# A change to a kernel

A Trainium2 kernel in raw Bass. Each change is traced through the code before it is run; then its result is given, and at the end why.

## The inputs

From the reference program:

~~~python
D_MODEL = 2048
BATCH = 1
SEQ = 256
DEPTH = 2
PLE_DIM = 256
POOL_EXPAND = 2
E_POOL = POOL_EXPAND * D_MODEL
POOL_WINDOWS = (2, 4, 8, 16)
N_POOL_GROUPS = len(POOL_WINDOWS)
G_POOL = E_POOL // N_POOL_GROUPS
N_HEADS = D_MODEL // 128
Q_RANK = 512
KV_RANK = 512
NOPE_DIM = 128
ROPE_DIM = 64
V_DIM = 128
QK_DIM = NOPE_DIM + ROPE_DIM
E_MLA = N_HEADS * V_DIM
ROPE_THETA = 10000.0
Q_BLOCK = 128
SM_SCALE = QK_DIM ** -0.5
NEG_INF = -1e30
EPS = 1e-6
N_POOL_LAYERS = (DEPTH + 1) // 2
N_MLA_LAYERS = DEPTH // 2
MLA_IN_DIM = Q_RANK + KV_RANK + ROPE_DIM + E_MLA
DEPTH_2 = 1
MEM_LEN = 256
HEAD_DIM = 64
A_WIDTH = 3 * D_MODEL // 8
A_HEADS = A_WIDTH // HEAD_DIM
A_PATTERNS = ((128, 1), (512, 4), (2048, 16))
B_WIDTH = D_MODEL // 4
B_HEADS = B_WIDTH // HEAD_DIM
BLOCK_Q = 128
C_HEADS = 4
C_VW = 3 * D_MODEL // 8
C_DV = C_VW // C_HEADS
C_DK = C_DV // 2
C_KW = C_HEADS * C_DK
C_GATE_RANK = 16
C_GATE_TAU = 16.0
C_CHUNK = 64
MIX_WIDTH = A_WIDTH + B_WIDTH + C_VW
def setup_inputs(seed=0):
    out = dict(first_inputs(seed))
    for name, value in second_inputs(seed + 1).items():
        if name != "x":
            out[name + "_2"] = value
    return out
def setup_inputs(seed=0):
    import zlib
    import numpy as np
    out = dict(_drawn_inputs(seed))
    spreads = {}
    factors = {'pool_scale': 2.949,
     'mla_q_norm': 4.87,
     'mla_kv_norm': 3.716,
     'ple_norm': 8.0,
     'mem_norm_2': 8.0,
     'f_bias_2': 64.0,
     'c_gate_b_2': 7.554,
     'c_norm_2': 5.779,
     'norm_cross_2': 8.0,
     'conv_b_2': 38.233,
     'norm_ffn_2': 8.0}
    for name, (base, spread) in spreads.items():
        noise = np.random.default_rng([zlib.crc32(name.encode()), seed]).standard_normal(out[name].shape)
        drawn = base * np.exp(spread * noise) if base else spread * noise
        out[name] = __import__('jax').numpy.asarray(drawn.astype(out[name].dtype))
    for name, factor in factors.items():
        out[name] = (out[name] * factor).astype(out[name].dtype)
    return out
~~~

## The kernel

This version passes the check below. Parts that the changes do not touch are left out, as marked.

~~~python
import math
from collections import namedtuple
from contextlib import ExitStack, contextmanager
import numpy as np
import concourse.bass as bass
from concourse import mybir
F32, F32R, I32 = mybir.dt.float32, mybir.dt.float32r, mybir.dt.int32
ACT = mybir.ActivationFunctionType
ALU = mybir.AluOpType
AXX = mybir.AxisListType.X
D = 2048
T = 256
KT = D // 128
NCH = D // 512
# ... lines 15 to 21 left out
A_H, B_H, C_H, C_DK, C_DV = 12, 8, 4, 96, 192
# ... lines 23 to 31 left out
D_FF = 5504
FKT = D_FF // 128
# ... lines 34 to 40 left out
RAW, RING, LEAD = 8, 4, 3
# ... lines 42 to 47 left out
GAIN_TILES = [
# ... lines 49 to 53 left out
GAIN = {name: 128 * t + sum(n for _, n in tile[:k]) for t, tile in enumerate(GAIN_TILES) for k, (name, _) in enumerate(tile)}
# ... lines 55 to 98 left out
    def at(self, name, k=0):
        v = self.n.get(name, 0) + k
        return self.reg * self.per[name] + v if self.reg is not None and self.per.get(name) else v
# ... lines 102 to 113 left out
def units_of(nkt, width=512):
# ... lines 115 to 118 left out
def build(nc, a, out):
# ... lines 120 to 122 left out
    def S(name):
        if name not in sems:
            sems[name] = ctx.enter_context(nc.semaphore(name))
        return sems[name]
    base = (nc.sbuf_base + 63) // 64 * 64
    limit = nc.sbuf_usable_end
    def at(name, off, shape, dt=F32):
        size = int(np.prod(shape[1:])) * 4
        assert base + off + size <= limit, (name, base + off + size - limit)
        return nc.alloc_sbuf_tensor_at(name, shape, dt, offset=base + off)[:]
# ... lines 133 to 144 left out
    junk = fixed("junk", [128, 512])
    sums = fixed("square_sums", [128, 16, 2, 4])
    ms = fixed("mean_square", [128, 16, 2])
    rt = fixed("root", [128, 16, 2])
    rstd = fixed("rstd", [128, 16, 2])
# ... lines 150 to 152 left out
    def arena(name, off, shape, dt=F32):
        return at(name, A0 + off, shape, dt)
    xh = arena("x_hi", 0, [128, KT, T], F32R)
    xl = arena("x_lo", 16384, [128, KT, T], F32R)
# ... lines 157 to 228 left out
    crow, ncrow = junk[0:B_H, 0:256], junk[0:B_H, 256:512]
# ... lines 230 to 233 left out
    cnb = arena("c_norm", Z0 + 4 * Z_W + 4096, [128, C_DV])
    assert 4096 + 9 * 512 <= 3 * A_W * 4 and 4096 + C_DV * 4 <= 3 * A_W * 4
    gq = arena("gla_q_T", 0, [96, C_H, T])
    gk = arena("gla_k_T", 4096, [96, C_H, T])
    ge = [arena(f"gla_decay{n}", o, [96, C_H, T]) for n, o in enumerate((8192, 26624))]
    gqs = [arena(f"gla_q_decayed{n}", o, [96, C_H, T]) for n, o in enumerate((12288, 32768))]
# ... lines 240 to 245 stand in the diff
    fy = arena("ffn_y", 32768, [128, FKT, T])
    fgs = arena("ffn_gate", 109568, [128, 2, 512])
    fvs = arena("ffn_val", 113664, [128, 2, 512])
    fcv = arena("ffn_conv", 117760, [128, 4, T])
    fyl = arena("ffn_y_lo", 32768, [128, FKT, T], F32R)
    fyh = arena("ffn_y_hi", 76800, [128, FKT, T], F32R)
    fgain = arena("final_gain", 0, [128, D])
    fout = arena("final_out", 8192, [128, 2, D])
# ... lines 254 to 278 left out
    def evacuated(eng, linear):
        for back in (2, 1):
            c = CHUNKS_END[linear] - back
            eng.wait_ge(S(f"mm_free{c % 2}"), c // 2 + 2)
# ... lines 283 to 285 left out
    def chunk_out(eng, linear, c, of=4):
        n = CHUNKS_END[linear] - of + c
        eng.wait_ge(S(f"mm_free{n % 2}"), n // 2 + 2)
# ... lines 289 to 296 left out
    vectors = {"pre0": a["pre_norm"][0], "pre1": a["pre_norm"][1], "ple0": a["ple_norm"][0], "ple1": a["ple_norm"][1],
# ... lines 298 to 312 left out
        before = None
# ... lines 314 to 329 left out
    def _(sp):
        t = Tally()
        def unit(src, kts, width):
            slot = t.n.get("unit", 0) % RAW
            sp.wait_ge(S("w_lo"), t.at("unit", 1))
            if t.reg is not None:
                sp.sem_inc(S("units_begun"), 1)
            n = len(kts) * width
            dst = raw[:, slot, 0:n].rearrange("p (k n) -> p k n", n=width)
            sp.dma_start(dst, src).then_inc(S(f"raw_full{slot}"), 16)
            t.add("unit")
        def chunk(w, nkt, col, width=512):
            for kts in units_of(nkt, width):
                unit(w[:, kts[0]:kts[-1] + 1, bass.ds(col, width)], kts, width)
        def load(dst, src, sem):
            sp.dma_start(dst, src).then_inc(S(sem), 16)
        load(ident, a["c_ident"], "ident_in")
        load_gains(sp, (0,), "rows_in0")
        for tt in range(2):
            load(h[:, tt, :], a["x"][0, tt * 128:(tt + 1) * 128, :], "h_in")
        load(band.rearrange("p w n -> p (w n)"), a["c_band"], "band_in")
        with sp.Fori(0, WB) as g, t.loop(g, WB, unit=UNITS_POOL):
            for half in range(2):
                for c in range(2):
                    chunk(w_pool, KT, g * 1024 + (half * E_POOL + c * 512))
# ... lines 355 to 358 left out
        with sp.Fori(0, 2) as g, t.loop(g, 2, unit=32):
            for c in range(2):
                chunk(w_pout, 32, g * 1024 + c * 512)
        def columns(w, col=0):
            with sp.Fori(0, 2) as g, t.loop(g, 2, unit=16):
                for c in range(2):
                    chunk(w, KT, g * 1024 + (c * 512 + col))
        def layer_end(n):
            for c in range(NCH):
# ... lines 368 to 370 left out
        for c in range(7):
            chunk(w_min, KT, c * MIN_W, MIN_W)
        for c in range(6):
            chunk(w_uq, 4, c * 512)
        with sp.Fori(0, 2) as g, t.loop(g, 2, unit=8):
# ... lines 376 to 379 left out
        for c in range(2):
            chunk(w_ckv, KT, c * 512)
        for col, width in Z_FIRST:
            chunk(w_in2, KT, col, width)
        with sp.Fori(0, 2) as g, t.loop(g, 2, unit=16):
            for c in range(2):
                chunk(w_in2, KT, g * 2 * ZW + (c + 4) * ZW, ZW)
        for col, width in Z_LAST:
            chunk(w_in2, KT, col, width)
        chunk(w_out2, KT, 0)
        def forget_rows(dst, heads, ones_row, sums, sem):
            n = heads.stop - heads.start
            load(dst[ones_row:ones_row + 1].rearrange("o h t -> o (h t)"), a["c_ones"][:, 0:n * T], sem)
            load(dst[1 - ones_row:2 - ones_row].rearrange("o h t -> o (h t)"), sums[heads, :], sem)
        sp.wait_ge(S("at_L"), AT["a"] + 8)
        forget_rows(cq2, slice(0, 8), 0, crow, "forget_q")
        sp.wait_ge(S("at_stage"), AT["b"])
        forget_rows(ck2[:, 4:8, :], slice(0, 4), 1, ncrow, "forget_k0")
        sp.wait_ge(S("at_L"), AT["b"])
        forget_rows(ck2[:, 0:4, :], slice(4, 8), 1, ncrow, "forget_k1")
        for c in range(1, NCH):
            chunk(w_out2, KT, c * 512)
        chunk(w_cq, KT, 0)
        for c in range(NCH):
            chunk(w_co, 4, c * 512)
        with sp.Fori(0, 10) as g, t.loop(g, 10, unit=16):
            chunk(w_up, KT, g * 512 + D_FF)
            chunk(w_up, KT, g * 512)
        chunk(w_up, KT, 5120 + D_FF, 384)
        chunk(w_up, KT, 5120, 384)
# ... lines 410 to 419 stand in the diff
        pe.sem_inc(S("w_used"), RING)
        def take_bank():
            b = t.n.get("bank", 0) % 4
            pe.wait_ge(S(f"t_free{b}"), t.at(f"bank{b}", 1))
            t.add("bank")
            t.add(f"bank{b}")
            return b
# ... lines 427 to 445 left out
        def chunk(xhi, xlo, nkt, width=512, ready=None):
            s = t.n.get("chunk", 0) % 2
            pe.wait_ge(S(f"mm_free{s}"), t.at(f"set{s}", 1))
            units = units_of(nkt, width)
            for kts in units:
                slot = t.n.get("unit", 0) % RING
                pe.wait_ge(S("w_lo"), t.at("unit", RAW + 1))
                for n, k in enumerate(kts):
# ... lines 454 to 457 left out
                    for tt in range(2):
                        tok = slice(tt * 128, tt * 128 + 128)
# ... lines 460 to 468 left out
        def first_chunk(src, source_ready=None, width=512, banks_ready=None):
# ... lines 470 to 474 left out
            def ready(k):
                if k % 2 == 0:
                    if k // 2 + 3 < KT // 2:
# ... lines 478 to 484 left out
            chunk(xh, xl, KT, width, ready)
        def linear(src, source_ready=None, banks_ready=None):
            first_chunk(src, source_ready, banks_ready=banks_ready)
            for _ in range(3):
                chunk(xh, xl, KT)
        def columns(xhi=xh, xlo=xl, nkt=KT, turns=2, ready=None, width=512):
# ... lines 491 to 503 left out
        xpose(h, KT)
# ... lines 505 to 539 left out
        columns(yh, yl, 32, ready=lambda k: pe.wait_ge(S("y_lo"), Y_PIECES.index(k) + 1) if k in Y_PIECES else None)
# ... lines 541 to 550 left out
        for tt in range(2):
# ... lines 552 to 572 left out
        def attention(parts, chunks):
            def step(j, head):
# ... lines 575 to 580 left out
                if head(0):
# ... lines 582 to 590 left out
                    pe.sem_inc(S("heads_begun"), 1)
# ... lines 592 to 655 left out
        for tt in range(2):
# ... lines 657 to 660 left out
        for tt in range(2):
# ... lines 662 to 670 left out
        for _, width in Z_LAST:
            chunk(xh, xl, KT, width)
        attention([DILATED, FORGETTING], "z")
        for hd in range(C_H):
# ... lines 675 to 692 left out
        for tt in range(2):
# ... lines 694 to 711 left out
        for hd in range(C_H):
# ... lines 713 to 734 left out
        def up_turn(width, next_width):
            chunk(xh, xl, KT, width)
            gate_out(width)
            chunk(xh, xl, KT, next_width)
            s = t.n["chunk"] % 2
            to_features(fvs, width, s, t.at(f"set{s}", 1))
        with pe.Fori(0, 9) as g, t.loop(g, 9, unit=16, chunk=2, set0=1, set1=1, bank=4, bank0=1, bank1=1, bank2=1, bank3=1):
            up_turn(512, 512)
        up_turn(512, 384)
        chunk(xh, xl, KT, 384)
# ... lines 745 to 752 left out
        for c in range(NCH):
            chunk(fyh, fyl, FKT, ready=None if c else y_ready)
        assert t.n["unit"] == TOTAL_UNITS and t.n["chunk"] == CHUNKS_END["down"], t.n
    @block.scalar
    def _(act):
        t = Tally()
        def hi(k):
            for _ in range(k):
                u = t.n.get("unit", 0)
                if t.reg is not None or u < TOTAL_UNITS:
                    slot = u % RAW
                    full = 16 * (u // RAW + 1)
                    act.wait_ge(S(f"raw_full{slot}"), t.reg * (t.per["unit"] * 16 // RAW) + full if t.reg is not None else full)
                    act.wait_ge(S("w_used"), t.at("unit", 1))
                    act.activation(w_hi[:, u % RING, :], raw[:, slot, :], ACT.Copy).then_inc(S("w_hi"), 1)
                t.add("unit")
        def chunk(units):
            hi(units)
            s = t.n.get("chunk", 0) % 2
            t.add("chunk")
            act.wait_ge(S("w_used"), t.at("unit", RING - LEAD))
            return s
        def skip(units):
            hi(units)
            t.add("chunk")
        def xpose_hi(dst, nkt, g0=None):
            for g in range(nkt // 2):
                act.wait_ge(S("t_full"), t.at("bank", 1))
                bank = TB(t.n["bank"] % 4)
                if g0 is None:
                    last = act.activation(dst[:, 2 * g:2 * g + 2, :].rearrange("p k n -> p (k n)"), bank, ACT.Copy)
                else:
                    for k in range(2):
                        last = act.activation(dst[:, 2 * g + k, :], bank[:, k * 256:k * 256 + 256], ACT.Copy,
                                              scale=gain[:, g0 + 2 * g + k:g0 + 2 * g + k + 1])
                last.then_inc(S("x_hi"), 1)
                t.add("bank")
        def square(src, dst, scale=1.0, width=512):
            if t.n.get("junk"):
                act.wait_ge(S("junk_written"), t.at("junk"))
            act.activation(junk[:, 0:width], src, ACT.Square, scale=scale, accum_out=dst).then_inc(S("junk_written"), 1)
            t.add("junk")
        def squares(src, slot):
            for tt in range(2):
                for c in range(NCH):
                    square(src[:, tt, c * 512:(c + 1) * 512], sums[:, slot, tt, c:c + 1])
            act.wait_ge(S("junk_written"), t.at("junk"))
            act.sem_inc(S(f"sums{slot}"), 1)
        def first_chunk(g0=None, src=None, slot=None, between=None):
            for g in range(KT // 2):
                xpose_hi(xh[:, 2 * g:2 * g + 2, :], 2, None if g0 is None else g0 + 2 * g)
                hi(1)
                if between:
                    between(g)
                if src is not None:
                    c, tt = g // 2, g % 2
                    square(src[:, tt, c * 512:(c + 1) * 512], sums[:, slot, tt, c:c + 1])
            if src is not None:
                act.wait_ge(S("junk_written"), t.at("junk"))
                act.sem_inc(S(f"sums{slot}"), 1)
# ... lines 813 to 815 left out
            act.wait_ge(S("w_used"), t.at("unit", RING - LEAD))
            if src is not None:
                act.wait_ge(S(f"rstd{slot}"), 1)
            return s
        def root(slot):
            act.wait_ge(S(f"mean_square{slot}"), 1)
            act.activation(rt[:, slot, :], ms[:, slot, :], ACT.Sqrt).then_inc(S(f"root{slot}"), 1)
        def read_out(s, dst, func=ACT.Copy, scale=None, width=512):
# ... lines 824 to 830 stand in the diff
            last = act.activation(dst, TB(b)[src], ACT.Copy)
            if more:
                last = act.activation(more[0], TB(b)[src], ACT.Copy, scale=more[1])
            last.then_inc(S(f"t_free{b}"), 1)
            t.add("bank")
        def gain_columns(tiles):
            b = t.n.get("bank", 0) % 4
            act.wait_ge(S("t_full"), t.at("bank", 1))
            for n in tiles:
                r = sum(x for _, x in GAIN_TILES[n])
                last = act.activation(gain[:, n * 128:n * 128 + r], TB(b)[:, n * 128:n * 128 + r], ACT.Copy)
            last.then_inc(S(f"t_free{b}"), 1)
# ... lines 843 to 849 stand in the diff
        act.wait_ge(S("rope_reduced"), 2)
        act.activation(rc_sin, ang, ACT.Sin)
        act.activation(rc_cos, red, ACT.Sin).then_inc(S("rope_tables"), 1)
        act.wait_ge(S("rstd0"), 1)
        with act.Fori(0, WB) as g, t.loop(g, WB, unit=UNITS_POOL, chunk=6, bank=8):
            for c in range(2):
                read_out(chunk(8), lambda tt: ut[:, tt, c * 512:c * 512 + 512], scale=0)
            for c in range(2):
                read_out(chunk(8), lambda tt: sg[:, tt, c * 512:c * 512 + 512], ACT.Silu, scale=0)
                if c == 0:
                    xpose_hi(plh, 8)
            for c in range(2):
                skip(4)
            for c in range(2):
                for k2 in range(2):
                    b = t.n["bank"] % 4
                    act.wait_ge(S("t_full"), t.at("bank", 1))
                    for k in range(2):
                        f = c * 4 + 2 * k2 + k
                        last = act.activation(y32[:, bass.ds(g * 8 + f, 1), :].rearrange("p o n -> p (o n)"),
                                              TB(b)[:, k * 256:k * 256 + 256], ACT.Copy,
                                              scale=gain[:, bass.ds(g * 8 + (GAIN["pool_scale"] + f), 1)])
# ... lines 872 to 875 left out
        for n in range(6):
            k = slice(Y_PIECES[n], Y_PIECES[n + 1])
            act.activation(yh[:, k, :], y32[:, k, :], ACT.Copy).then_inc(S("y_hi"), 1)
        def mixer_chunk(s, slot, c):
            for tt in range(2):
                square(MM(s, tt), sums[:, slot, tt, c:c + 1])
            read_out(s, lambda tt: outt[:, tt, c * 512:(c + 1) * 512])
        def layer_end(n, slot):
            root(slot)
            for c in range(NCH):
                read_out(chunk(1), lambda tt: proj[:, tt, c * 512:(c + 1) * 512])
            for c in range(NCH):
                s = first_chunk(GAIN[f"ple{n}"], h, slot + 1) if c == 0 else chunk(8)
                act.wait_ge(S("gated"), 4 * n + c + 1)
                read_out(s, lambda tt: sig[:, c % 2, tt, :], ACT.Sigmoid, scale=slot + 1)
        xpose_hi(ph, 2)
        for c in range(NCH):
            mixer_chunk(chunk(16), 1, c)
        layer_end(0, 1)
        s = first_chunk(GAIN["pre1"], h, 3)
        def latent(s, tt, c0, c1, col, slot, part):
            square(MM(s, tt)[:, c0:c1], sums[:, slot, tt, part:part + 1], rstd[:, 3, tt:tt + 1], c1 - c0)
            return act.activation(lat[:, tt, col:col + c1 - c0], MM(s, tt)[:, c0:c1], ACT.Copy, scale=rstd[:, 3, tt:tt + 1])
        for tt in range(2):
# ... lines 900 to 903 left out
        for tt in range(2):
# ... lines 905 to 909 left out
        for tt in range(2):
            latent(s, tt, 0, more, 2 * MIN_W, 5, 1)
            act.activation(kpe[:, tt, :], MM(s, tt)[:, more:more + ROPE], ACT.Copy, scale=rstd[:, 3, tt:tt + 1])
            last = act.activation(gm[:, tt, 0:MIN_W - more - ROPE], MM(s, tt)[:, more + ROPE:MIN_W], ACT.Silu, scale=rstd[:, 3, tt:tt + 1])
        last.then_inc(S(f"mm_free{s}"), 1)
        for c in range(4):
# ... lines 916 to 918 left out
            if c == 2:
                hi(2)
                from_bank(kpt, (slice(0, 64), slice(0, 256)))
                xpose_hi(qlh, 4, GAIN["q_norm"])
# ... lines 923 to 926 left out
        for c in range(6):
            read_out(chunk(2), lambda tt: qt[:, tt, c * 512:(c + 1) * 512], scale=4)
            if c == 0:
                xpose_hi(klh, 4, GAIN["kv_norm"])
# ... lines 931 to 933 left out
        def attention(parts):
            def step(j, head):
                if head(3):
                    s, (at, hd) = slot(j, 3), head(3)
                    act.wait_ge(S("at_PT"), t.at("at", j - 2))
                    act.activation(PTS[s].rearrange("p k n -> p (k n)")[:, 0:at.keys0 + 256], TB(s)[:, 0:at.keys0 + 256], ACT.Copy)\
                       .then_inc(S("at_PTE"), 1)
                if head(0):
                    s, (at, hd) = slot(j, 0), head(0)
                    act.wait_ge(S("at_T"), t.at("at", 1 + j))
                    if at is MLA:
                        act.activation(QP[s], ps[0:ROPE, s, 0:256], ACT.Copy)
                    act.activation(QK[s][0:at.d], TB(s)[0:at.d, :].rearrange("p (m n) -> p m n", m=2), ACT.Copy).then_inc(S("at_TE"), 1)
# ... lines 947 to 956 left out
        xpose_hi(ph, 2)
        for c in range(NCH):
            mixer_chunk(chunk(8) if c else first_chunk(), 6, c)
        layer_end(1, 6)
        for c in range(2):
            read_out(chunk(8) if c else first_chunk(GAIN["mem"], memt, 8), lambda tt: kvm[:, tt, c * 512:(c + 1) * 512], scale=8)
        from_bank(relrow, (slice(0, A_H), slice(0, 384)))
# ... lines 964 to 967 left out
        z_out(first_chunk(GAIN["mix"], h, 9), *Z_FIRST[0])
        act.wait_ge(S("rel_out"), 16)
        for hd in range(A_H):
# ... lines 971 to 973 left out
        for n in range(A_H // 2):
            from_bank(relb[:, 2 * n:2 * n + 2, :].rearrange("p h n -> p (h n)"), (slice(0, 128), slice(0, 512)))
            if n % 2:
                hi(1)
        z_out(chunk(5), *Z_FIRST[2])
        act.wait_ge(S("ones_set"), 2)
        from_bank(glt[0:16, :], (slice(0, 16), slice(0, 256)))
        z_out(chunk(8), *Z_FIRST[3])
        t.add("bank", 2)
        hi(3)
# ... lines 984 to 988 left out
        from_bank(crow, (slice(0, B_H), slice(0, 256)), ncrow, -1.0)
# ... lines 990 to 993 left out
        for col, width in Z_LAST:
# ... lines 995 to 997 left out
        for hd in range(C_H):
            act.wait_ge(S("t_full"), t.at("bank", 1))
            b = t.n["bank"] % 4
            act.activation(gq[:, hd, :], TB(b)[0:C_DK, 0:256], ACT.Copy, scale=C_DK ** -0.5)
            act.activation(gk[:, hd, :], TB(b)[0:C_DK, 256:512], ACT.Copy).then_inc(S(f"t_free{b}"), 1)
# ... lines 1003 to 1009 left out
               .then_inc(S("gla_e"), 1)
        for tt in range(2):
            last = act.activation(mix[:, tt, A_W + B_W:D], z[:, tt, Z_RC:Z_RC + C_VW], ACT.Silu)
        last.then_inc(S("rc_silu"), 1)
        t.add("bank", 2 + 1 + 2 * 7)
        def gla_norm(g):
# ... lines 1016 to 1025 stand in the diff
        act.wait_ge(S("gla_o"), 1)
        first_chunk(between=gla_norm)
        for c in range(1, NCH):
            skip(8)
        products(act, "out2")
        read_out(first_chunk(GAIN["cross"], h, 10), lambda tt: cqt[:, tt, :], scale=10)
        attention([CROSS])
        heads_done(act, "end")
        xpose_hi(xh, 4)
        for c in range(NCH):
            skip(2)
        products(act, "co")
        read_out(first_chunk(GAIN["ffn"], h, 11), lambda tt: fgs[:, tt, :], scale=11)
        def silu_conv(width):
            act.wait_ge(S("conv_done"), t.at("conv", 1))
# ... lines 1041 to 1069 stand in the diff
        t = Tally()
        dve.sem_inc(S("w_lo"), RAW)
        for name in ("mm_free0", "mm_free1", "t_free0", "t_free1", "t_free2", "t_free3"):
            dve.sem_inc(S(name), 1)
        dve.sem_inc(S("gated"), 2)
        dve.sem_inc(S("at_done"), 4)
        dve.sem_inc(S("at_PTE"), 4)
        def link(ins):
            ins.then_inc(S("dve_chain"), 1)
            t.add("chain")
            dve.wait_ge(S("dve_chain"), t.at("chain"))
        def lo(k):
            for _ in range(k):
                u = t.n.get("unit", 0)
                if t.reg is not None or u < TOTAL_UNITS:
                    dve.wait_ge(S("w_hi"), t.at("unit", 1))
                    dve.tensor_tensor(w_lo[:, u % RING, :], raw[:, u % RAW, :], w_hi[:, u % RING, :].bitcast(F32), ALU.subtract)\
                       .then_inc(S("w_lo"), 1)
                t.add("unit")
        def chunk(units):
            lo(units)
            s = t.n.get("chunk", 0) % 2
            t.add("chunk")
            dve.wait_ge(S("w_used"), t.at("unit", RING - LEAD))
            return s
        def skip(units):
            lo(units)
            t.add("chunk")
        def xpose_lo(dst, hi_part, nkt, g0=None):
            for g in range(nkt // 2):
                dve.wait_ge(S("x_hi"), t.at("xh", 1))
                b = t.n["bank"] % 4
                if g0 is None:
                    k = slice(2 * g, 2 * g + 2)
                    last = dve.tensor_tensor(dst[:, k, :].rearrange("p k n -> p (k n)"), TB(b),
                                             hi_part[:, k, :].rearrange("p k n -> p (k n)").bitcast(F32), ALU.subtract)
                else:
                    for k in range(2):
                        c = g0 + 2 * g + k
                        last = dve.scalar_tensor_tensor(dst[:, 2 * g + k, :], TB(b)[:, k * 256:k * 256 + 256], gain[:, c:c + 1],
                                                        hi_part[:, 2 * g + k, :].bitcast(F32), ALU.mult, ALU.subtract)
                last.then_inc(S(f"t_free{b}"), 1)
                t.add("bank")
                t.add("xh")
        def first_chunk(g0=None, slot=None, between=None):
            for g in range(KT // 2):
                k = slice(2 * g, 2 * g + 2)
                xpose_lo(xl[:, k, :], xh[:, k, :], 2, None if g0 is None else g0 + 2 * g)
                lo(1)
# ... lines 1119 to 1125 left out
        def mean(slot, width, cols=NCH):
            link(dve.reduce_sum(ms[:, slot, :], sums[:, slot, :, 0:cols], AXX))
            dve.tensor_scalar(ms[:, slot, :], ms[:, slot, :], 1.0 / width, EPS, ALU.mult, ALU.add).then_inc(S(f"mean_square{slot}"), 1)
        def inverse(slot):
            dve.wait_ge(S(f"root{slot}"), 1)
            dve.reciprocal(rstd[:, slot, :], rt[:, slot, :]).then_inc(S(f"rstd{slot}"), 1)
            dve.wait_ge(S(f"rstd{slot}"), 1)
        def norm(slot, width=D):
            dve.wait_ge(S(f"sums{slot}"), 1)
# ... lines 1135 to 1137 left out
        link(dve.tensor_copy(posf, posi))
        for tt in range(2):
            last = dve.tensor_scalar(ang[:, tt, :], freqs, posf[:, tt:tt + 1], None, ALU.mult)
        link(last)
        ROUND = 1.5 * 2.0 ** 23
        PI = float(np.float32(3.1415925))
        link(dve.tensor_scalar(turns_, ang, 1.0 / (2 * math.pi), None, ALU.mult))
        link(dve.tensor_scalar(turns_, turns_, ROUND, ROUND, ALU.add, ALU.subtract))
        link(dve.scalar_tensor_tensor(ang, turns_, -6.28125, ang, ALU.mult, ALU.add))
        link(dve.scalar_tensor_tensor(ang, turns_, -(2 * math.pi - 6.28125), ang, ALU.mult, ALU.add))
        link(dve.tensor_scalar(red, ang, math.pi / 2, math.pi, ALU.add, ALU.is_gt))
        link(dve.tensor_scalar(red, red, -2 * math.pi, math.pi / 2, ALU.mult, ALU.add))
# ... lines 1150 to 1159 stand in the diff
            for c in range(3):
                skip(8)
            xpose_lo(pll, plh, 8)
            skip(8)
            for c in range(2):
                s = chunk(4)
                if c == 0:
                    for k in range(2):
                        dve.wait_ge(S(f"mm_free{k}"), t.reg * 3 + (t.n["chunk"] - 1) // 2 + 1)
                for tt in range(2):
                    last = dve.tensor_tensor(mxs[:, c, tt, :], MM(s, tt), sg[:, tt, c * 512:(c + 1) * 512], ALU.mult)
                last.then_inc(S(f"mm_free{s}"), 1)
            t.add("bank", 4)
        for n in range(6):
            k = slice(Y_PIECES[n], Y_PIECES[n + 1])
            dve.wait_ge(S("y_hi"), n + 1)
            dve.tensor_tensor(yl[:, k, :], y32[:, k, :], yh[:, k, :].bitcast(F32), ALU.subtract).then_inc(S("y_lo"), 1)
        def columns(turns=2, units=8):
            with dve.Fori(0, turns) as g, t.loop(g, turns, unit=2 * units, chunk=2):
                for c in range(2):
                    skip(units)
        def layer_end(n, slot, mixer):
            evacuated(dve, mixer)
            mean(slot, D)
            inverse(slot)
            def update(c):
                cols = slice(c * 512, c * 512 + 512)
                dve.wait_ge(S("post_gained"), 4 * n + c + 1)
                for tt in range(2):
                    last = dve.scalar_tensor_tensor(h[:, tt, cols], outt[:, tt, cols], rstd[:, slot, tt:tt + 1], h[:, tt, cols],
                                                    ALU.mult, ALU.add)
                last.then_inc(S(f"h_post{n}"), 1)
            update(0)
            skip(1)
            update(1)
            for c in range(3):
                skip(1)
            first_chunk(GAIN[f"ple{n}"], slot + 1, lambda g: update(g + 2) if g < 2 else None)
            evacuated(dve, f"proj{n}")
            for c in range(NCH):
                if c:
                    lo(8)
                    t.add("chunk")
                dve.wait_ge(S("w_used"), t.at("unit", RING - LEAD))
                k = t.n["chunk"] - 1
                dve.wait_ge(S(f"mm_free{k % 2}"), k // 2 + 2)
                if c < NCH - 1:
                    gate_times_proj(c)
                    add_gated(c)
        def gate_times_proj(c):
            for tt in range(2):
                last = dve.tensor_tensor(sig[:, c % 2, tt, :], sig[:, c % 2, tt, :], proj[:, tt, c * 512:(c + 1) * 512], ALU.mult)
            link(last)
# ... lines 1213 to 1217 left out
        def last_gated(g):
            if g == 0:
                gate_times_proj(NCH - 1)
            if g == 1:
                add_gated(NCH - 1)
        def rope(x1, x2, cos, sin, tmp):
            link_all = [dve.tensor_tensor(tmp[0], x1, cos, ALU.mult), dve.tensor_tensor(tmp[1], x2, sin, ALU.mult),
                        dve.tensor_tensor(tmp[2], x2, cos, ALU.mult), dve.tensor_tensor(tmp[3], x1, sin, ALU.mult)]
            link(link_all[-1])
            dve.tensor_tensor(x1, tmp[0], tmp[1], ALU.subtract)
            return dve.tensor_tensor(x2, tmp[2], tmp[3], ALU.add)
        def early_latents():
            chunk_out(dve, "mla_in", 1, of=7)
            chunk_out(dve, "mla_in", 2, of=7)
# ... lines 1232 to 1238 left out
        xpose_lo(pl, ph, 2)
        columns(units=16)
        layer_end(0, 1, "pool_out")
        first_chunk(GAIN["pre1"], 3, last_gated)
        for c in range(1, 7):
            skip(8)
# ... lines 1245 to 1257 left out
        for tt in range(2):
# ... lines 1259 to 1265 left out
        def attention(parts):
            def step(j, head):
# ... lines 1268 to 1280 left out
                if head(1):
# ... lines 1282 to 1284 left out
                    for q, (c0, nk) in enumerate(((0, at.keys0), (at.keys0, 256))):
                        src, dst = ps[:, s, c0:c0 + nk], LG_[s][:, c0:c0 + nk]
                        if at is CROSS:
                            last = dve.tensor_scalar(dst, src, scale, None, ALU.mult)
                        else:
                            mask = relb[:, bass.ds(hd, 1), :].rearrange("p o n -> p (o n)") if at is DILATED else causal
                            last = dve.scalar_tensor_tensor(dst, src, scale, mask[:, 256 - nk:256], ALU.mult, ALU.add)
                    link(last)
                    for q, (c0, nk) in enumerate(((0, at.keys0), (at.keys0, 256))):
                        last = dve.reduce_max(nmx[:, s, q:q + 1], LG_[s][:, c0:c0 + nk], AXX, negate=True)
# ... lines 1295 to 1298 left out
        xpose_lo(pl, ph, 2)
        first_chunk()
        for c in range(1, NCH):
            skip(8)
        layer_end(1, 6, "mla_out")
        first_chunk(GAIN["mem"], 8, last_gated)
        skip(8)
        t.add("bank")
        first_chunk(GAIN["mix"], 9)
        skip(8)
        t.add("bank", A_H // 2)
        skip(8)
        t.add("bank")
        skip(8)
        gate_columns_out(dve)
        link(dve.tensor_tensor(la[:, :, C_KW:C_KW + B_H], z[:, :, Z_FL:Z_FL + B_H], fbias.unsqueeze(1).broadcast_to([128, 2, B_H]), ALU.add))
        for tt in range(2):
# ... lines 1316 to 1320 left out
        link(dve.tensor_scalar(lm, la, 0.0, None, ALU.min))
        dve.scalar_tensor_tensor(la, la, 0.0, lm, ALU.max, ALU.subtract).then_inc(S("gate_abs"), 1)
        lo(3)
        dve.wait_ge(S("gate_exp"), 2)
        link(dve.tensor_tensor(lgd, lm, la, ALU.subtract))
        dve.tensor_scalar(lf8, lgd[:, :, C_KW:C_KW + B_H], 8.0, None, ALU.mult).then_inc(S("log_forget"), 1)
        skip(5)
        t.add("bank")
        skip(8)
        columns(2)
        for _ in Z_LAST:
            skip(8)
        evacuated(dve, "z")
# ... lines 1334 to 1336 left out
        t.add("bank", C_H)
        dve.wait_ge(S("gla_in"), 48)
        def attn_part(tt, lv, first=False):
            dve.wait_ge(S("t_full"), t.at("bank", 1))
            b = t.n["bank"] % 4
            src = TB(b).rearrange("p (h n) -> p h n", h=C_H)
            if first:
                ins = dve.tensor_tensor(gat[:, tt], src, gmask[:, 0, :].unsqueeze(1).broadcast_to([128, C_H, 128]), ALU.mult)
            elif lv == 0:
                ins = dve.tensor_copy(gat[:, 2], src)
            else:
                ins = dve.copy_predicated(gat[:, tt], gmask[:, lv, :].bitcast(I32).unsqueeze(1).broadcast_to([128, C_H, 128]), src)
            ins.then_inc(S(f"t_free{b}"), 1)
            t.add("bank")
        for tt in range(2):
            attn_part(tt, 0, True)
        banks_read(dve, t)
        def decayed(lv):
            dve.wait_ge(S("gla_e"), lv + 1)
            dve.tensor_tensor(gqs[lv % 2], gq, ge[lv % 2], ALU.mult)
            dve.tensor_tensor(gks[lv % 2], gk, ge[lv % 2], ALU.mult).then_inc(S("gla_s"), 1)
# ... lines 1358 to 1362 left out
            for tt in range(2 if lv else 1):
                attn_part(tt, lv)
        dve.wait_ge(S("gla_o"), 1)
        for tt in range(2):
            last = dve.tensor_copy(oc[:, tt], ps[:, 0:4, tt * C_DV:(tt + 1) * C_DV])
        link(last)
        dve.sem_inc(S("gla_out_read"), 1)
# ... lines 1370 to 1376 stand in the diff
                link(dve.reciprocal(cst[:, 2, :], cst[:, 1, :]))
                link(dve.tensor_tensor(oc8, oc8, cst[:, 2, :].unsqueeze(2).broadcast_to([128, 8, C_DV]), ALU.mult))
            if g == 2:
                dve.wait_ge(S("rc_gate"), 1)
                mc = mix[:, :, A_W + B_W:D]
                dve.tensor_tensor(mc, mc, oc.rearrange("p t h n -> p t (h n)"), ALU.mult).then_inc(S("mix_ready"), 1)
        def add_chunk(s, col):
# ... lines 1384 to 1388 left out
        dve.wait_ge(S("w_used"), t.at("unit", RING - LEAD))
        add_chunk(s, 0)
        for c in range(1, NCH):
            add_chunk(chunk(8), c * 512)
        first_chunk(GAIN["cross"], 10)
        attention([CROSS])
        xpose_lo(xl, xh, 4)
        for c in range(NCH):
            add_chunk(chunk(2), c * 512)
        first_chunk(GAIN["ffn"], 11)
        def up_turn(width, tile, then, units=8):
            nt = width // 128
            s = chunk(units)
            for tt in range(2):
                last = dve.tensor_scalar(fvs[:, tt, 0:width], MM(s, tt)[:, 0:width], rstd[:, 11, tt:tt + 1], None, ALU.mult)
            last.then_inc(S(f"mm_free{s}"), 1)
            lo(min(then, 1))
            b0 = t.n["bank"] % 4
            bank = lambda k: TB((b0 + k // 2) % 4)[:, (k % 2) * 256:(k % 2) * 256 + 256]
            col = lambda name, k: gain[:, bass.ds(tile + (GAIN[name] + k), 1)]
            dve.wait_ge(S("t_full"), t.at("bank", 2))
            for k in range(nt):
                last = dve.tensor_scalar(fcv[:, k, :], bank(k), col("conv_w2", k), col("conv_b", k), ALU.mult, ALU.add)
            link(last)
            lo(min(then, 1))
            for k in range(nt):
                last = dve.scalar_tensor_tensor(fcv[:, k, 1:T], bank(k)[:, 0:T - 1], col("conv_w1", k), fcv[:, k, 1:T], ALU.mult, ALU.add)
            link(last)
            lo(min(then, 1))
            for k in range(nt):
                last = dve.scalar_tensor_tensor(fcv[:, k, 2:T], bank(k)[:, 0:T - 2], col("conv_w0", k), fcv[:, k, 2:T], ALU.mult, ALU.add)
                if k == 1:
                    last.then_inc(S(f"t_free{b0}"), 1)
            link(last)
            dve.sem_inc(S(f"t_free{(b0 + 1) % 4}"), 1)
            dve.sem_inc(S("conv_done"), 1)
            t.add("bank", 2)
            t.add("conv")
            if then > 3:
                skip(then - 3)
            dve.wait_ge(S("t_full"), t.at("bank", 2))
            dve.wait_ge(S("conv_silu"), t.at("conv"))
            for k2 in range(2):
                n = min(2, nt - 2 * k2)
                b = t.n["bank"] % 4
                ins = dve.tensor_tensor(fy[:, bass.ds(tile + 2 * k2, n), :], fcv[:, 2 * k2:2 * k2 + n, :],
                                        TB(b)[:, 0:n * 256].rearrange("p (k n) -> p k n", n=256), ALU.mult)
                ins.then_inc(S("y_pairs") if k2 else S(f"t_free{b}"), 1)
                t.add("bank")
            dve.wait_ge(S("y_pairs"), t.at("pair", 1))
            dve.sem_inc(S(f"t_free{b}"), 1)
# ... lines 1440 to 1463 stand in the diff
        Q = {"mla": lambda hd: qt[:, :, bass.ds(hd * 192, 192)], "a": lambda hd: z[:, :, bass.ds(hd * 64 + Z_QA, 64)],
             "b": lambda hd: z[:, :, bass.ds(hd * 64 + Z_QB, 64)]}
        K = {"mla": lambda hd: kv[:, :, bass.ds(hd * 256, 128)], "a": lambda hd: z[:, :, bass.ds(hd * 64 + Z_KA, 64)],
             "b": lambda hd: z[:, :, bass.ds(hd * 64 + Z_KB, 64)]}
        def stage(part, first=None):
            def rows_of(s, hd):
                pool.tensor_copy(QP[s][0:2, :], cq2[:, bass.ds(hd, 1), :].rearrange("p o n -> p (o n)")).then_inc(S("rows_staged"), 1)
# ... lines 1471 to 1486 left out
        def load(dst, src, sem):
            pool.dma_start(dst, src).then_inc(S(sem), 16)
        def layer_end(n):
            products(pool, "pool" if n == 0 else "ukv", 8)
            load(pgain, a["post_norm"][n:n + 1, :].broadcast_to([128, D]), f"post_gain_in{n}")
            pool.wait_ge(S(f"post_gain_in{n}"), 16)
            for c in range(NCH):
                chunk_out(pool, ("pool_out", "mla_out")[n], c)
                cols = slice(c * 512, c * 512 + 512)
                for tt in range(2):
                    last = pool.tensor_tensor(outt[:, tt, cols], outt[:, tt, cols], pgain[:, cols], ALU.mult)
                last.then_inc(S("post_gained"), 1)
        load(posi, a["positions"].rearrange("o (t p) -> p (o t)", p=128), "pos_in")
        load(freqs, a["c_freq"].broadcast_to([128, 32]), "pos_in")
        load_gains(pool, (1, 2, 3), "rows_in1")
        load(causal, a["c_causal"], "causal_in")
        load(ptok, tokens(a["p"][0, 0]), "ple_in0")
        layer_end(0)
        products(pool, "proj0")
        load(ptok, tokens(a["p"][1, 0]), "ple_in1")
        def first_mla(j):
            if j == 0:
                pool.wait_ge(S("q_roped"), 2)
            chunk_out(pool, "ukv", j // 2, of=8)
        stage(MLA, first_mla)
        layer_end(1)
        load(memt, tokens(a["mem_2"][0]), "mem_in")
# ... lines 1514 to 1516 left out
        load(relone, a["c_rel"], "rel_tables")
        load(flip, a["c_flip"], "rel_tables")
        pool.wait_ge(S("ones_set"), 2)
        load(reltab[0:BUCKETS, :], a["rel_table_2"], "rel_tables")
        load(w2a[0:16, :], a["c_gate_w2_2"][0], "hyb_in")
        load(w2a[16:17, :], a["c_gate_b_2"], "hyb_in")
        load(fbias, a["f_bias_2"].broadcast_to([128, B_H]), "hyb_in")
        load(trio, a["c_trio"], "hyb_in")
        stage(DILATED, lambda j: chunk_out(pool, "z", 5, of=13))
        stage(FORGETTING)
        heads_done(pool, "b")
        load(gmask.rearrange("p l n -> p (l n)"), a["c_masks"], "gla_in")
        load(dmat.rearrange("p l n -> p (l n)"), a["c_decay"], "gla_in")
        load(cnb, a["c_norm_2"].broadcast_to([128, C_DV]), "gla_in")
        pool.wait_ge(S("gla_in"), 48)
        pool.wait_ge(S("rc_silu"), 1)
        mc8 = mix[:, :, A_W + B_W:D].rearrange("p t (h n) -> p t h n", n=C_DV)
        for tt in range(2):
            last = pool.tensor_tensor(mc8[:, tt], mc8[:, tt], cnb.unsqueeze(1).broadcast_to([128, C_H, C_DV]), ALU.mult)
# ... lines 1536 to 1541 stand in the diff
        "rel_table_2", "mem_norm_2", "norm_final_2", "norm_mix_2", "w_in_2", "f_bias_2", "c_gate_w2_2", "c_gate_b_2",
        "c_norm_2", "w_out_2", "norm_cross_2", "w_cq_2", "w_ckv_2", "w_co_2", "norm_ffn_2", "w_up_2", "conv_w_2",
        "conv_b_2", "w_down_2"]
def kernel(**inputs):
    import concourse.bacc as bacc
    from concourse.bass_utils import run_bass_kernel_spmd
    nc = bacc.Bacc("TRN2", target_bir_lowering=False, num_devices=1)
# ... lines 1549 to 1557 left out
~~~

## The check

Each version is built for the chip and then run in the instruction-level simulator with its race detector on. The run must end, and the outputs must be finite and agree with the reference within bounds. A version can fail by a data race, a semaphore race, a deadlock, NaN or inf, wrong values, a read of memory that it has not written, or a refusal by the build. The simulator fills memory that was never written with NaN and refuses most reads of bytes that still belong to an earlier tile.

## Change 1, to the kernel above

~~~diff
--- before.py
+++ after.py
@@ -240,6 +240,7 @@
     gks = [arena(f"gla_k_decayed{n}", o, [96, C_H, T]) for n, o in enumerate((16384, 36864))]
     gat = arena("gla_attn", 20480, [128, 3, C_H, 128])
     oc = arena("gla_out", 40960, [128, 2, C_H, C_DV])
+    osq = arena("gla_squares", 32768, [128, 2, C_H, C_DV])
     cst = arena("gla_stats", 47104, [128, 3, 8])
     cqt = arena("cross_q", 32768, [128, 2, 512])
     cot = arena("cross_out", 36864, [128, 2, 512])
@@ -410,10 +411,11 @@
         for c in range(NCH):
             chunk(w_down, FKT, c * 512)
         assert t.n["unit"] == TOTAL_UNITS, t.n
-        for c in range(2):
-            sp.wait_ge(S("final"), c + 1)
-            load(out[0, c * 128:(c + 1) * 128, :], fout[:, c, :], "out_done")
-        sp.wait_ge(S("out_done"), 32)
+        for n in range(4):
+            tt, cols = n // 2, slice(n % 2 * 1024, n % 2 * 1024 + 1024)
+            sp.wait_ge(S("final"), n + 1)
+            load(out[0, tt * 128:(tt + 1) * 128, cols], fout[:, tt, cols], "out_done")
+        sp.wait_ge(S("out_done"), 64)
     @block.tensor
     def _(pe):
         t = Tally()
@@ -824,7 +826,6 @@
             for tt in range(2):
                 last = act.activation(dst(tt), MM(s, tt)[:, 0:width], func, scale=1.0 if scale is None else rstd[:, scale, tt:tt + 1])
             last.then_inc(S(f"mm_free{s}"), 1)
-        hi(LEAD)
         def from_bank(dst, src, *more):
             b = t.n["bank"] % 4
             act.wait_ge(S("t_full"), t.at("bank", 1))
@@ -843,7 +844,10 @@
             t.add("bank")
         gain_columns((0,))
         act.wait_ge(S("t_free0"), 2)
-        xpose_hi(xh, KT, GAIN["pre0"])
+        for g in range(KT // 2):
+            xpose_hi(xh[:, 2 * g:2 * g + 2, :], 2, GAIN["pre0"] + 2 * g)
+            if g in (2, 4, 6):
+                hi(LEAD // 3)
         gain_columns((1, 2, 3))
         squares(h, 0)
         root(0)
@@ -1016,10 +1020,7 @@
             if g == 0:
                 act.wait_ge(S("gla_out_read"), 1)
                 for tt in range(2):
-                    for hd in range(C_H):
-                        square(oc[:, tt, hd, :], cst[:, 0, tt * C_H + hd:tt * C_H + hd + 1], width=C_DV)
-                act.wait_ge(S("junk_written"), t.at("junk"))
-                act.sem_inc(S("gla_squares"), 1)
+                    act.activation(osq[:, tt], oc[:, tt], ACT.Square).then_inc(S("gla_squares"), 1)
             if g == 1:
                 act.wait_ge(S("gla_ms"), 1)
                 act.activation(cst[:, 1, :], cst[:, 0, :], ACT.Sqrt).then_inc(S("gla_root"), 1)
@@ -1041,29 +1042,41 @@
             act.activation(fcv[:, 0:width // 128, :], fcv[:, 0:width // 128, :], ACT.Silu).then_inc(S("conv_silu"), 1)
             t.add("conv")
             t.add("bank", 4)
-        def up_turn(width, next_width):
-            skip(8)
+        def up_turn(width, next_width, units=8):
+            skip(units)
             hi(4)
             silu_conv(width)
             read_out(chunk(4), lambda tt: fgs[:, tt, 0:next_width], scale=11, width=next_width)
         with act.Fori(0, 9) as g, t.loop(g, 9, unit=16, chunk=2, conv=1, bank=4):
             up_turn(512, 512)
-        up_turn(512, 384)
-        for n in range(4):
-            act.wait_ge(S("y_pairs"), 2 * n + 2)
-            act.activation(fyh[:, 8 * n:8 * n + 8, :], fy[:, 8 * n:8 * n + 8, :], ACT.Copy).then_inc(S("fy_hi"), 1)
+        def square_out(c):
+            chunk_out(act, "down", c)
+            for tt in range(2):
+                square(h[:, tt, c * 512:(c + 1) * 512], sums[:, 12, tt, c:c + 1])
+        def y_hi(n):
+            k = slice(8 * n, min(8 * n + 8, FKT))
+            act.wait_ge(S("y_pairs"), 2 * n + 2 if n < 4 else 11)
+            act.activation(fyh[:, k, :], fy[:, k, :], ACT.Copy).then_inc(S("fy_hi"), 1)
+        for n in range(2):
+            y_hi(n)
             hi(2)
+        up_turn(512, 384, 4)
+        for n in range(2, 4):
+            y_hi(n)
+            hi(2)
+        hi(4)
         t.add("chunk")
         hi(3)
         silu_conv(384)
-        act.wait_ge(S("y_pairs"), 11)
         for n in range(4, 6):
-            k = slice(8 * n, min(8 * n + 8, FKT))
-            act.activation(fyh[:, k, :], fy[:, k, :], ACT.Copy).then_inc(S("fy_hi"), 1)
+            y_hi(n)
         for c in range(NCH):
             skip(len(units_of(FKT)) - (0 if c else 3))
-        evacuated(act, "down")
-        squares(h, 12)
+            if c:
+                square_out(c - 1)
+        square_out(NCH - 1)
+        act.wait_ge(S("junk_written"), t.at("junk"))
+        act.sem_inc(S("sums12"), 1)
         root(12)
     @block.vector
     def _(dve):
@@ -1150,10 +1163,12 @@
         link(dve.tensor_tensor(red, red, ang, ALU.add))
         dve.tensor_scalar(red, red, PI, -PI, ALU.min, ALU.max).then_inc(S("rope_reduced"), 1)
         dve.tensor_scalar(ang, ang, PI, -PI, ALU.min, ALU.max).then_inc(S("rope_reduced"), 1)
-        lo(LEAD)
         t.add("bank")
         dve.wait_ge(S("t_free0"), 2)
-        xpose_lo(xl, xh, KT, GAIN["pre0"])
+        for g in range(KT // 2):
+            xpose_lo(xl[:, 2 * g:2 * g + 2, :], xh[:, 2 * g:2 * g + 2, :], 2, GAIN["pre0"] + 2 * g)
+            if g in (2, 4, 6):
+                lo(LEAD // 3)
         t.add("bank")
         norm(0)
         with dve.Fori(0, WB) as g, t.loop(g, WB, unit=UNITS_POOL, chunk=6, bank=8, xh=4):
@@ -1370,7 +1385,10 @@
         oc8 = oc.rearrange("p t h n -> p (t h) n")
         def gla_norm(g):
             if g == 0:
-                dve.wait_ge(S("gla_squares"), 1)
+                for tt in range(2):
+                    dve.wait_ge(S("gla_squares"), tt + 1)
+                    last = dve.reduce_sum(cst[:, 0, tt * C_H:tt * C_H + C_H], osq[:, tt], AXX)
+                link(last)
                 dve.tensor_scalar(cst[:, 0, :], cst[:, 0, :], 1.0 / C_DV, EPS, ALU.mult, ALU.add).then_inc(S("gla_ms"), 1)
             if g == 1:
                 dve.wait_ge(S("gla_root"), 1)
@@ -1440,24 +1458,29 @@
             t.add("pair")
         with dve.Fori(0, 9) as g, t.loop(g, 9, unit=16, chunk=2, chain=3, bank=4, conv=1, pair=1):
             up_turn(512, g * 4, 8)
-        up_turn(512, 36, 8)
         def y_lo(n):
             k = slice(8 * n, min(8 * n + 8, FKT))
             dve.wait_ge(S("fy_hi"), n + 1)
             dve.tensor_tensor(fyl[:, k, :], fy[:, k, :], fyh[:, k, :].bitcast(F32), ALU.subtract).then_inc(S("fy_lo"), 1)
-        for n in range(4):
+        for n in range(2):
             y_lo(n)
             lo(2)
+        up_turn(512, 36, 8, units=4)
+        for n in range(2, 4):
+            y_lo(n)
+            lo(2)
+        lo(4)
         up_turn(384, 40, 3, units=0)
         for n in range(4, 6):
             y_lo(n)
         for c in range(NCH):
             add_chunk(chunk(len(units_of(FKT)) - (0 if c else 3)), c * 512)
         norm(12)
-        dve.wait_ge(S("final_gain_in"), 16)
+        dve.wait_ge(S("final_gained"), NCH)
         for tt in range(2):
-            dve.scalar_tensor_tensor(fout[:, tt, :], h[:, tt, :], rstd[:, 12, tt:tt + 1], fgain, ALU.mult, ALU.mult)\
-               .then_inc(S("final"), 1)
+            for c in range(2):
+                cols = slice(c * 1024, c * 1024 + 1024)
+                dve.tensor_scalar(fout[:, tt, cols], fout[:, tt, cols], rstd[:, 12, tt:tt + 1], None, ALU.mult).then_inc(S("final"), 1)
     @block.gpsimd
     def _(pool):
         t = Tally()
@@ -1536,6 +1559,13 @@
         last.then_inc(S("rc_gate"), 1)
         products(pool, "up")
         load(fgain, a["norm_final_2"].unsqueeze(0).broadcast_to([128, D]), "final_gain_in")
+        pool.wait_ge(S("final_gain_in"), 16)
+        for c in range(NCH):
+            chunk_out(pool, "down", c)
+            cols = slice(c * 512, c * 512 + 512)
+            for tt in range(2):
+                last = pool.tensor_tensor(fout[:, tt, cols], h[:, tt, cols], fgain[:, cols], ALU.mult)
+            last.then_inc(S("final_gained"), 1)
     ctx.close()
 _INS = ["x", "p", "positions", "pre_norm", "post_norm", "pool_w_in", "pool_w_group", "pool_scale", "pool_w_out", "mla_w_in",
         "mla_q_norm", "mla_w_uq", "mla_kv_norm", "mla_w_ukv", "mla_w_out", "ple_norm", "ple_w_gate", "ple_w_proj", "mem_2",
~~~

### Trace

**1. Inventory, in diff order.**
- Arena: `osq` at 32768, [128,2,4,192], 6144 bytes.
- SP: four output DMAs of 1024 columns, waits on `final` 1..4, then `out_done` 64.
- ACT start: `hi(LEAD)` becomes one `hi(1)` after transpose groups 2, 4, 6.
- ACT GLA norm: eight `square` calls become two Square activations into `osq`, each raising `gla_squares`.
- ACT FFN end: `y_hi(0)`, `y_hi(1)` move ahead of turn 10; squares of `h` run per down chunk.
- DVE start: mirror of the `hi` change with `lo`.
- DVE GLA norm: two `reduce_sum` into `cst[:, 0]`.
- DVE FFN end: `y_lo(0)`, `y_lo(1)` move; the final scale works in place on `fout` in four pieces.
- Pool: `fout = h * fgain` per 512 columns, semaphore `final_gained`.

**2. `osq` bytes.** It covers 32768..38912. `gqs[1]` holds 32768..36864, `gks[1]` 36864..40960, `oc` 40960..47104, `cqt` 32768..36864, `cot` from 36864. Could PE still read `gqs[1]`? ACT first passes `act.wait_ge(S("gla_out_read"), 1)`, which DVE raises after `dve.wait_ge(S("gla_o"), 1)` and a linked copy out of PSUM. DVE therefore reads PE's finished output, and its own `decayed` writes precede that copy in its strict FIFO. A buffer live across GLA could not lie under `gqs[1]`/`gks[1]`. At the other end, ACT writes `cqt` only after `act.wait_ge(S("gla_ms"), 1)`, and `gla_ms` follows both reduces through `link(last)`. Both ends hold.

**3. GLA arithmetic.** `osq[:, tt]` is [128,4,192]; the reduce over X gives [128,4], matching `cst[:, 0, tt*4:tt*4+4]`. Two increments meet waits 1 and 2. The reduces write disjoint columns; `link` waits for the second, and the FIFO finishes the first earlier. DVE rewrites `oc8` at g == 1, after `gla_squares` reached 2, so ACT's reads of `oc` are over. The removed `junk_written` wait guarded only the accumulated sums, which no longer exist. The junk tally drops by eight together with its increments, so later `t.at("junk")` values agree. `junk` also holds `crow`, but the next writer is now later than before.

**4. Start of ACT and DVE.** LEAD // 3 = 1, three times, total 3 as before. Slice g uses `xh[:, 2g:2g+2]` and gain base `GAIN["pre0"] + 2g`; the inner loop runs once with k = 0, 1, the same columns. Is there a cycle? The gain tile takes bank 0, groups 0..7 take banks 1,2,3,0,1,2,3,0. Group 4 needs DVE's group 0; group 6 needs DVE's group 2, before its `lo(1)`; group 7 needs group 3, after `lo(1)`, which needs ACT's `hi(1)` after group 2. That `hi` waits for `raw_full0` 16 and `w_used` 1, and `pe.sem_inc(S("w_used"), RING)` gives 4. SP gets through units 0..7 on the initial `w_lo` of 8. Unit 8 waits for `w_lo` 9, and SP has issued the ident, gain, `h` and band loads by then. The chain runs forward only. The waits `t_free0` 2 that guard `gain` stay on both engines.

**5. FFN unit counts.** ACT after the loop: formerly 8+4+4, then 8, then 3. Now 2+2+4+4+4 = 16, then 2+2+4 = 8, then 3. At `silu_conv(512)` 12 units are issued in both. DVE: 2+2+4 = 8 at the value chunk, three single `lo`, `skip(5)`: 16; then 8. DVE needs 11 units before `conv_done`, ACT supplies 12 before waiting for it. Every count matches at each `chunk` wait.

**6. Can the early `y_hi` hang or read too soon?** `y_pairs` rises once per turn of four k tiles. n = 0 needs 2, n = 1 needs 4, n = 2 needs 6, n = 3 needs 8; nine turns have run. n = 4, 5 need 11, the total. DVE's turn 9 needs `conv_silu` and PE's gate chunk 10; ACT issued those units before reaching `y_hi(0)`. DVE's `y_lo(0)` then waits for `fy_hi` 1, which depends on nothing later in DVE. No cycle.

**7. `fyh` bytes.** Each k is 1024 bytes from 76800; k = 0..15 ends at 93184, below `fgs` at 109568 (k = 32). Slices n = 4, 5, which overlie `fgs`, `fvs`, `fcv`, still wait for 11. `fyl` replaces `fy` in place only after `fy_hi`, and turns 10 and 11 write k = 36 and above. The early slices touch nothing those turns use.

**8. Squares per down chunk.** `chunk_out` waits for `n // 2 + 2`: one initial credit plus `n // 2 + 1` releases of that set, the same condition `evacuated` used for the last two chunks. The body of `add_chunk` is partly left out; the former squares took the same release as proof that `h` was updated. For c = 1, ACT stages chunk 1 plus three lead units, then waits for chunk 0's release. DVE adds chunk 0 before its `lo` for chunk 1, so no wait points back to ACT. The last call waits for chunk 3, and `sums12` follows a full `junk_written` wait. Columns written by DVE and read by ACT differ in every overlap.

**9. Pool's `fout`.** It covers 8192..24576, over `xh` and `xl`. May PE still be reading them? `chunk_out(pool, "down", 0)` passes after DVE consumed PE's down chunk 0, and PE's up matmuls complete before it in program order. `fgain` ends at 8192, and its landing is awaited by `final_gain_in` 16. All operands are fp32 in SBUF, legal for GpSimd, which has no PSUM port. The increment sits on the second `tensor_tensor`; each Q7 core finishes its share in sequence, and completion needs all eight, so both halves are written. Pool reads `h` columns after their chunk's release, and each chunk writes other columns.

**10. Final scale.** DVE waits for `final_gained` 4, all columns. `norm(12)` still supplies `rstd`. The in-place operand overlaps exactly element for element. The order is tt outer, halves inner, which matches SP's `n // 2`, `n % 2`. Four DMAs give 64, and only the full total is awaited. The product `h * gain * rstd` is the former value up to rounding.

**11. Weighing.** No fault emerges. The riskiest new access is Pool writing `fout` over PE's `xh`/`xl`, closed by `chunk_out(pool, "down", c)`; next is `osq` over `gqs[1]`/`gks[1]`, closed by `gla_out_read`. Remaining risk lies in omitted helper bodies. The forecast is that the version will pass.

Verdict before the run: it passes the check (chance of passing: 91 in 100).

### Result

The version passed the check.

## Why change 1 passed

A near version failed with a data race:

~~~text
RaceCondition: Single-core race (core 0)
WRITE(ffn_y_hi_182) without proper synchronization with prior op READ(ffn_val_179) which is PE instruction #10555, but this WRITE is only synchronized with PE instructions through #10525.
Prior Instruction I-10502 :  PE Matmult out=[dt.float32@ps_set+3200:[[4096, 128], [1, 128]]] in=[dt.float32@identity_53_set:[[128, 128], [1, 128]], dt.float32@ffn_val_179_set+768:[[1024, 128], [1, 128]]] start_tensor_calc=True stop_tensor_calc=True is_transpose=True tile_size=(128, 128) tile_position=(0, 0)  update:S[t_full]++1
[cut]
~~~

From that version to this one:

~~~diff
--- before.py
+++ after.py
@@ -1056,5 +1056,5 @@
         def y_hi(n):
             k = slice(8 * n, min(8 * n + 8, FKT))
-            act.wait_ge(S("y_pairs"), min(2 * n + 2, 11))
+            act.wait_ge(S("y_pairs"), 2 * n + 2 if n < 4 else 11)
             act.activation(fyh[:, k, :], fy[:, k, :], ACT.Copy).then_inc(S("fy_hi"), 1)
         for n in range(2):
~~~

The tightest place is the high part of the down input, because `fyh` runs over the up projection's buffers. It starts at 76800 with 1024 bytes per k. Slice n = 4 (k = 32..39) is 109568..117760, exactly `fgs` and `fvs`. Slice n = 5 (k = 40..42) is 117760..120832, inside `fcv`.

In the last turn `silu_conv(384)` waits only for `conv_done`. The code prints `gate_out(width)` before `to_features(fvs, ...)` in PE's `up_turn`. The conv bank wait therefore likely says nothing about the later transposes of `fvs`.

`y_pairs` rises once per turn, on DVE's product. In turn 11 DVE makes that product after waiting for the two further banks that hold the `fvs` features. Hence `2 * n + 2 if n < 4 else 11` puts slices 4 and 5 after all reads of `fvs`.

The near version's `min(2 * n + 2, 11)` gave 10 for n = 4, which turn 10 already meets. Its message names the pair: the write of `ffn_y_hi` against PE's transpose from `ffn_val_179_set+768`. That start is tt = 1, column 256, the third tile of a half, which fits the last width of 384. The write was ordered only through PE #10525 and the read needed #10555. The buffer overlap comes from the code, the missing order from the message.

The trace in hindsight. The forecast was right. Step 7 decided it: it placed `fgs` at k = 32 and found that slices 4 and 5 "still wait for 11", the exact value the near version lacked for n = 4. It did not say which reads the 11 protects, and step 11 ranked the `fout` and `osq` overlays above this one. Steps 6 and 8 lean on left-out bodies of `gate_out` and `add_chunk`. The simulator's pass settles, for the checker, the doubts about both overlays, the `hi`/`lo` start order and the in-place final scale. It shows nothing about the chip; no run there is shown.

To carry over. When a staged write is gathered into a helper with a computed wait threshold, work out each slice's byte range and check that the threshold for slices lying over still-read buffers covers the last reader, not merely the slice's own inputs.
